# A change to a kernel

A Trainium2 kernel in Tile. Each change is traced through the code before it is run; then its result is given, and at the end why.

## The inputs

From the reference program:

~~~python
D_MODEL = 2048
BATCH = 1
SEQ = 256
DEPTH = 1
GRID_W = 64
MIX_W = D_MODEL
RWKV_W = MIX_W // 2
ATTN_W = MIX_W - RWKV_W
HEAD_DIM = 64
RWKV_HEADS = RWKV_W // HEAD_DIM
ATTN_Q_HEADS = ATTN_W // HEAD_DIM
ATTN_KV_HEADS = 4
KV_GROUPS = ATTN_Q_HEADS // ATTN_KV_HEADS
KV_W = ATTN_KV_HEADS * HEAD_DIM
DECAY_LORA = 96
AAA_LORA = 96
GATE_LORA = 256
GN_EPS = 64e-5
ROPE_THETA = 10000.0
ROPE_AXIS_DIM = HEAD_DIM // 2
Q_BLOCK = 128
NORM_EPS = 1e-6
PEER_HEADS = 8
PEER_KEY_DIM = 256
PEER_HALF = PEER_KEY_DIM // 2
N_KEYS = 128
N_EXPERTS = N_KEYS * N_KEYS
PEER_TOPK = 16
PEER_CHUNK = 128
RWKV_SPLITS = (RWKV_W, 2 * RWKV_W, 3 * RWKV_W,
               3 * RWKV_W + DECAY_LORA, 3 * RWKV_W + 2 * DECAY_LORA,
               3 * RWKV_W + 2 * DECAY_LORA + AAA_LORA, 3 * RWKV_W + 2 * DECAY_LORA + 2 * AAA_LORA)
RWKV_COLS = 3 * RWKV_W + 2 * DECAY_LORA + 2 * AAA_LORA + GATE_LORA
IN_SPLITS = (RWKV_COLS, RWKV_COLS + ATTN_W, RWKV_COLS + ATTN_W + KV_W)
def setup_inputs(seed: int = 0) -> dict:
    key = jax.random.key(seed)
    ks = jax.random.split(key, 32)
    L, D, C = DEPTH, D_MODEL, RWKV_W
    nrm = lambda k, shape, scale: jax.random.normal(k, shape, jnp.float32) * scale
    return {
        "x": nrm(ks[0], (BATCH, SEQ, D), 1.0),
        "w_in": nrm(ks[1], (L, D, IN_COLS), D ** -0.5),
        "mu_prev": jax.random.uniform(ks[2], (L, RWKV_COLS), jnp.float32, 0.0, 0.5),
        "mu_next": jax.random.uniform(ks[3], (L, RWKV_COLS), jnp.float32, 0.0, 0.5),
        "w0": jax.random.uniform(ks[4], (L, 2, C), jnp.float32, -6.0, -1.0),
        "w2": nrm(ks[5], (L, 2, DECAY_LORA, C), 0.5 * DECAY_LORA ** -0.5),
        "a0": nrm(ks[6], (L, 2, C), 0.1),
        "a2": nrm(ks[7], (L, 2, AAA_LORA, C), AAA_LORA ** -0.5),
        "g2": nrm(ks[8], (L, GATE_LORA, C), GATE_LORA ** -0.5),
        "k_k": 0.85 + nrm(ks[9], (L, C), 0.05),
        "k_a": 1.0 + nrm(ks[10], (L, C), 0.05),
        "r_k": nrm(ks[11], (L, RWKV_HEADS, HEAD_DIM), 0.1),
        "lnx_w": 1.0 + nrm(ks[12], (L, C), 0.02),
        "lnx_b": nrm(ks[13], (L, C), 0.01),
        "q_norm_w": 1.0 + nrm(ks[14], (L, HEAD_DIM), 0.02),
        "k_norm_w": 1.0 + nrm(ks[15], (L, HEAD_DIM), 0.02),
        "w_out": nrm(ks[16], (L, MIX_W, D), MIX_W ** -0.5),
        "norm1_w": 1.0 + nrm(ks[17], (L, D), 0.02),
        "norm2_w": 1.0 + nrm(ks[18], (L, D), 0.02),
        "w_pq": nrm(ks[19], (L, D, PEER_HEADS * PEER_KEY_DIM), D ** -0.5),
        "sub_keys": nrm(ks[20], (L, PEER_HEADS, 2, N_KEYS, PEER_HALF), PEER_HALF ** -0.5),
        "u_tab": nrm(ks[21], (L, N_EXPERTS, D), D ** -0.5),
        "v_tab": nrm(ks[22], (L, N_EXPERTS, D), 0.1),
        "normf_w": 1.0 + nrm(ks[23], (D,), 0.02),
    }
def setup_inputs(seed=0):
    import zlib
    import numpy as np
    out = dict(_drawn_inputs(seed))
    spreads = {}
    factors = {'w2': 5.91,
     'a0': 3.881,
     'k_k': 13.094,
     'k_a': 2.672,
     'lnx_w': 32.976,
     'lnx_b': 59.427,
     'q_norm_w': 8.0,
     'k_norm_w': 8.0,
     'norm1_w': 3.825,
     'norm2_w': 34.085,
     'normf_w': 8.29}
    for name, (base, spread) in spreads.items():
        noise = np.random.default_rng([zlib.crc32(name.encode()), seed]).standard_normal(out[name].shape)
        drawn = base * np.exp(spread * noise) if base else spread * noise
        out[name] = __import__('jax').numpy.asarray(drawn.astype(out[name].dtype))
    for name, factor in factors.items():
        out[name] = (out[name] * factor).astype(out[name].dtype)
    return out
~~~

## The kernel

This version passes the check below. Parts that the changes do not touch are left out, as marked.

~~~python
import math
import numpy as np
import concourse.bass as bass
import concourse.tile as tile
from concourse import mybir
F = mybir.dt.float32
R = mybir.dt.float32r
BF = mybir.dt.bfloat16
U32 = mybir.dt.uint32
I32 = mybir.dt.int32
AF = mybir.ActivationFunctionType
OP = mybir.AluOpType
AX = mybir.AxisListType
PSUM = bass.MemoryType.PSUM
DRAM = bass.MemoryType.DRAM
PRM = {}
_o = 0
for _n, _w in (("mp", 30), ("mn", 30), ("w0", 16), ("a0", 16), ("kk", 8), ("ka", 8), ("rk", 8),
               ("lw", 8), ("lb", 8), ("qn", 1), ("kn", 1), ("n1", 16), ("n2", 16)):
    PRM[_n] = (_o, _w)
    _o += _w
NPRM = _o
CST = {}
# ... lines 24 to 28 left out
NCST = _o
RAWB = 4
NSB = 26
AHEAD = 3
ROUTE = 21
IRATE = (3, 4)
STEP = 9999
EXPC = float(np.exp(-0.5))
def constants():
    c = np.zeros((128, NCST), np.float32)
    def put(n, v):
        o, w = CST[n]
        c[:, o:o + w] = v.reshape(128, w)
# ... lines 42 to 51 left out
    put("carry", np.tile((np.arange(256) % 64 != 0).astype(float), (128, 1)))
    rot = np.zeros((128, 128))
    for q in range(128):
        b = q % 32
        if b < 16:
            rot[q + 16, q] = -1.0
        else:
            rot[q - 16, q] = 1.0
    swp = np.zeros((128, 128))
# ... lines 61 to 64 left out
    for q in range(128):
        pos = (t // 64 if (q % 64) < 32 else t % 64).astype(np.float32)
        ang[q] = pos * inv[q % 16]
    put("iota", np.tile(np.arange(128.0), (128, 1)))
    return c, np.concatenate([rot, swp, np.cos(ang), np.sin(ang)], 1).astype(np.float32)
def layout(i):
# ... lines 71 to 84 left out
    def put(n, v):
        a, wd = PRM[n]
        prm[:v.shape[0], a:a + wd] = v
# ... lines 88 to 99 left out
    put("qn", np.tile(f("q_norm_w")[0], 2)[:, None])
    put("kn", np.tile(f("k_norm_w")[0], 2)[:, None])
# ... lines 102 to 106 left out
    o["l2"] = np.ascontiguousarray(l2.transpose(2, 1, 0, 3))
    o["g2"] = np.ascontiguousarray(f("g2")[0].reshape(2, 128, 4, 256).transpose(2, 1, 0, 3))
    o["wout"] = np.ascontiguousarray(f("w_out")[0].reshape(16, 128, 16, 128).transpose(2, 1, 0, 3))
    o["wpq"] = np.ascontiguousarray(f("w_pq")[0].reshape(16, 128, 16, 128).transpose(2, 1, 0, 3))
# ... lines 111 to 115 left out
class Counted:
    def __init__(self, engine):
        self.engine, self.n = engine, 0
    def __getattr__(self, name):
        f = getattr(self.engine, name)
        def run(*args, **kw):
            size = lambda x: math.prod(x.shape[1:]) if hasattr(x, "shape") else 0
            self.n += 60 + max(map(size, args[:2]))
            return f(*args, **kw)
        return run
def body(tc, a, out, dbg={}):
    nc = tc.nc
    V, S, G, T = Counted(nc.vector), nc.scalar, nc.gpsimd, nc.tensor
    open_pools = []
    def pool(name, bufs=1, space=None, side=None):
        kw = {k: v for k, v in (("space", space), ("side", side)) if v is not None}
        if space is None or space == PSUM:
            kw["reuse_waits"] = "tile"
        c = tc.tile_pool(name=name, bufs=bufs, **kw)
        p = c.__enter__()
        open_pools.append((p, c))
        return p
    def close(*ps_):
        for q in ps_:
            i = [x[0] for x in open_pools].index(q)
            open_pools.pop(i)[1].__exit__(None, None, None)
    def tap(name, t):
        if name in dbg:
            nc.sync.dma_start(dbg[name], t)
    def mm(o, l, r, start=True, stop=True):
        T.matmul(o, l, r, start=start, stop=stop, skip_group_check=True)
    def act(o, i, f=AF.Copy, **kw):
        S.activation(o, i, f, **kw)
    def tt(e, o, x, y, op):
        e.tensor_tensor(o, x, y, op=op)
    const = pool("const")
    cst = const.tile([128, NCST], F)
    prm = const.tile([128, NPRM], F)
    nc.sync.dma_start(prm, a["prm"])
    C = lambda n: cst[:, CST[n][0]:CST[n][0] + CST[n][1]]
    Pm = lambda n, j=0, w=1: prm[:, PRM[n][0] + j:PRM[n][0] + j + w]
    ident, ones, bones = C("ident"), C("ones"), C("bones")
    der = const.tile([128, 30 + 16 + 16 + 8 + 8], F)
# ... lines 159 to 170 left out
    rstdb = const.tile([128, 256], F)
    xtp = pool("xtp", side="right")
    def hole(k, shape, dt=F):
        return (xtp if k < 4 else ldp).tile(shape, dt, name=f"h{k}")
    yp = pool("yp", side="right")
    sgl = yp.tile([128, 2, 256], F)
    def mm3(ps, sH, sL, mH, mL, start, stop):
        mm(ps, sH, mH, start, False)
        mm(ps, sH, mL, False, False)
        mm(ps, sL, mH, False, stop)
    def rsqrt(pool_, o, x, n, scale, add, guard=None):
        w = pool_.tile([128, 4, n], F, name=f"rs{n}")
# ... lines 183 to 187 left out
        for it in range(3):
            tt(V, q, y, y, OP.mult)
            tt(V, q, q, h, OP.mult)
            V.scalar_tensor_tensor(o if it == 2 else y, q, 1.5, y, op0=OP.add, op1=OP.mult)
        if guard is not None:
            V.tensor_scalar(o, o, guard, None, op0=OP.min)
    def spread(p, s):
        for b in range(2):
            T.transpose(p[:, b * 128:(b + 1) * 128], s[:, b], ident)
    pp = pool("pp", 2, PSUM)
    ps = pool("ps", 1, PSUM)
    NB = {"pr": 2, "pt": 1, "pc": 3}
    def bank(tag="pr"):
        return ps.tile([128, 512], F, name=tag, bufs=NB[tag])
    def pj(w=256):
        return pp.tile([128, w], F, name="pj")
# ... lines 204 to 207 left out
    def load_piece():
        i = at_["load"]
        raws[i] = stp.tile([128, 8, 128], F, name="raw", bufs=RAWB)
        todo[i][0](raws[i])
        at_["load"] += 1
    def round_piece():
        i = at_["split"]
        H = stp.tile([128, 8, 128], R, name="wH", bufs=AHEAD + 1)
        L = stp.tile([128, 8, 128], R, name="wL", bufs=AHEAD + 1)
        act(H, raws[i])
        hl[i] = (H, L)
        at_["split"] += 1
    def rest_pieces():
        while at_["rest"] < at_["split"]:
            i = at_["rest"]
            H, L = hl[i]
            tt(todo[i][2], L, raws.pop(i), H.bitcast(F), OP.subtract)
            at_["rest"] += 1
    def split_piece():
        round_piece()
        rest_pieces()
    def go(late=False):
        i = at_["use"]
        while at_["load"] < min(len(todo), i + AHEAD + RAWB):
            if at_["load"] >= at_["split"] + RAWB:
                split_piece()
            load_piece()
        while at_["split"] < min(len(todo), i + AHEAD + 1):
            round_piece()
        if not late:
            rest_pieces()
        todo[i][1](*hl.pop(i))
        at_["use"] += 1
    def from_rows(src):
        return lambda raw: nc.sync.dma_start(raw, src)
    tasks, ends = [], []
    def step(late=False):
        now = list(ends)
# ... lines 246 to 249 left out
        if late:
            go(True)
        for t in list(tasks):
            tasks.remove(t)
            if next(t, StopIteration) is not StopIteration:
                tasks.append(t)
            if V.n >= STEP:
                break
        tasks[:0] = now
    xp, done, zs, sgl_, tl_ = {}, set(), {}, [], []
    def x_block(n, c, evict):
        def use(H, L):
            if c == 0:
                xp[n] = bank()[:, :256] if n == 24 else pj()
            for k in range(8):
                mm3(xp[n], H[:, k], L[:, k], xS[:, c + k, 0], xS[:, c + k, 1], c + k == 0, c + k == 15)
            if c:
                ends.append(evict(n, xp.pop(n)))
        return from_rows(a["win"][n, :, c:c + 8, :]), use, V
    def shift(n, p, zs):
        z = pools.get("at2", wk).tile([128, 256], F, name="z", bufs=3)
        tt(V, z, p, rstdb, OP.mult)
        act(zs, z, AF.Identity, scale=c0[:, n:n + 1])
        yield
        V.scalar_tensor_tensor(zs[:, 1:], z[:, :-1], Pm("mp", n), zs[:, 1:], op0=OP.mult, op1=OP.add)
        V.scalar_tensor_tensor(zs[:, :-1], z[:, 1:], Pm("mn", n), zs[:, :-1], op0=OP.mult, op1=OP.add)
    def ev_lora(n, p):
        if n == 24:
            tl_.append(wk.tile([128, 4, 256], F, name="tl"))
        t = tl_[0][:, n - 24] if n < 28 else sgl[:, n - 28]
        yield from shift(n, p, t)
        yield
        if n < 26:
            act(t, t, AF.Tanh)
        if n == 27:
            done.add("tl")
        elif n > 27:
            act(t, t, AF.Tanh, scale=0.5)
            G.tensor_scalar(t, t, 0.5, 0.5, op0=OP.mult, op1=OP.add)
            done.add(n)
    def ev_unit(n, p):
        nm, u, i = "rkv"[n // 8], n % 8 // 2, n % 2
        if i == 0:
            zs[nm, u] = wk.tile([128, 2, 256], F, name="z" + nm, bufs=2)
        yield from shift(n, p, zs[nm, u][:, i])
        done.add((n,))
    def ev_attn(n, p):
        g = (n - 30) // 2
        if g not in zA:
            zA[g] = (at if g in (0, 4) else pools["at2"]).tile([128, 2, 256], F, name=f"zA{g}")
        tt(V, zA[g][:, n % 2], p, rstdb, OP.mult)
        done.add((n,))
        yield
    pv2, vA, zA, pools = [], [], {}, {}
    def v_piece(c):
        def use(H, L):
            if c == 0:
                pv2.extend(pj() for _ in range(2))
                vA.append(at.tile([128, 2, 256], F, name="vA"))
            H, L = (t.rearrange("p (a b) n -> p a (b n)", b=2) for t in (H, L))
# ... lines 310 to 314 left out
            if c == 3:
                for b in range(2):
                    act(vA[0][:, b], pv2[b], AF.Identity, scale=rstd[:, b])
                done.add("V")
        return (lambda raw: nc.sync.dma_start(raw.rearrange("p (a b) n -> p a (b n)", b=2),
                                              a["wv"][:, 4 * c:4 * c + 4, :])), use, V
    def out_attn(n):
        def use(H, L):
            p = pj()
            for k in range(8):
                mm3(p, H[:, k], L[:, k], yS[0][:, 8 + k, 0], yS[0][:, 8 + k, 1], k == 0, k == 7)
            ends.append(add_out([(n, p)]))
        return from_rows(a["wout"][n, :, 8:16, :]), use, V
    def add_out(ps_):
        for n, p in ps_:
            tt(V, x2(n), p, x2(n), OP.add)
        yield
    def two_rows(m, c):
        def load(raw):
            nc.sync.dma_start(raw.rearrange("p (n k) m -> p n k m", n=2),
                              a["wout"][2 * m:2 * m + 2, :, c:c + 4, :].rearrange("n p k m -> p n k m"))
        return load
    def out_scan(m):
        def use(H, L):
            o = []
            for i in range(2):
                p = pj()
                for k in range(4):
                    mm3(p, H[:, 4 * i + k], L[:, 4 * i + k], yS[0][:, k, 0], yS[0][:, k, 1], k == 0, k == 3)
                o.append((2 * m + i, p))
            ends.append(add_out(o))
        return two_rows(m, 0), use, V
    sqs = {}
    def square_sum(n):
        for b in range(2):
            mm(pss[:, b:b + 1], sqs[n][:, b * 128:(b + 1) * 128], ones[:, 0:1], n + b == 3, n == 15)
    def late(m):
        def use(H, L):
            for i in range(2):
                n = 2 * m + i
                p = bank()[:, :256] if n % 2 else pj()
                for k in range(4):
                    mm3(p, H[:, 4 * i + k], L[:, 4 * i + k], yS[0][:, 4 + k, 0], yS[0][:, 4 + k, 1], k == 0, k == 3)
# ... lines 358 to 361 left out
                if n % 4 == 0:
                    sq[0] = s2p.tile([128, 4, 256], F, name="sq", bufs=2)
                act(sq[0][:, n % 4], x2(n), AF.Square)
        return two_rows(m, 4), use, V
    def rest(n):
        V.scalar_tensor_tensor(hh[:, n, 1], x2(n), Pm("n2", n), hh[:, n, 0].bitcast(F), op0=OP.mult, op1=OP.subtract)
        if n % 4 == 3:
            sqs[n] = s2p.tile([128, 256], F, name="sm", bufs=2)
            V.tensor_reduce(sqs[n], sq[0].rearrange("p k t -> p t k"), axis=AX.X, op=OP.add)
    sq = [None]
    LOW = -3.4e38
    qs, qp = {}, {}
    def wide(p, H, L, c):
        for k in range(8):
            mm(p, H[:, k], hh[:, c + k].rearrange("p x t -> p (x t)"), c + k == 0, False)
            mm(p[:, 0:256], L[:, k], hh[:, c + k, 0], False, c + k == 15)
    def query(n, c):
        def use(H, L):
            if c == 0:
                qp[n] = bank() if n % 2 else pj(512)
            wide(qp[n], H, L, c)
            if c:
                p = qp.pop(n)
                qs[n] = s2p.tile([128, 256], F, name="q", bufs=3)
                act(qs[n], p[:, 256:512])
                tt(V, qs[n], p[:, 0:256], qs[n], OP.add)
        return from_rows(a["wpq"][n, :, c:c + 8, :]), use, G
    def top16(vo, io, x, w):
        V.max(vo[:, 0:8], x)
        V.max_index(io[:, 0:8], vo[:, 0:8], x)
        V.match_replace(w, vo[:, 0:8], x, LOW)
        V.max(vo[:, 8:16], w)
        V.max_index(io[:, 8:16], vo[:, 8:16], w)
    scs = {}
    def scores_of(n):
        p = bank("pc").rearrange("p (a b) -> p a b", b=128)
        for b in range(2):
            mm(p[:, b], qs[n][:, b * 128:(b + 1) * 128], skT[:, n])
        scs[n] = skp.tile([128, 2, 128], F, name="sc", bufs=2)
        for b in range(2):
            act(scs[n][:, b], p[:, b], AF.Copy, scale=rstd2[:, b])
    def search(n, b):
        w = skp.tile([128, 128], F, name="mr", bufs=2)
        top16(val[:, b, n], idx[:, b, n], scs[n][:, b], w)
    SX, sp = [], []
    Sb, upp = {}, {}
    def up(i, j, c, eng):
        def use(H, L):
            if c == 0:
                upp[i, j] = bank() if j else pj(512)
            p = upp[i, j]
            wide(p, H, L, c)
            if c:
                if not j:
                    Sb[i] = SX[0][:, i % NSB] if i % NSB < 16 else sp[0].tile([128, 2, 256], F, name="S")
                act(Sb[i][:, j], p[:, 256:512])
                tt(V, Sb[i][:, j], p[:, 0:256], Sb[i][:, j], OP.add)
        return from_rows(a["u"][2 * i + j, :, c:c + 8, :]), use, eng
    pd = {}
    def down(g, dc, e0, eng):
        last = g == 15 and dc == 3
        def part(b, e0, H, L):
            aH, aL = aHL[g]
            t = slice(b * 128, (b + 1) * 128)
            for e in range(2):
                mm3(pd[0][b], aH[:, e0 + e, t], aL[:, e0 + e, t], H[:, e], L[:, e], e0 + e == 0, e0 + e == 7)
        def use(H, L):
            H, L = (t.rearrange("p (e a) b -> p e (a b)", e=2) for t in (H, L))
            if e0 == 0:
                pd[0] = [bank("pc") for _ in range(2)]
            if last and e0 == 4:
                pd[1] = H, L
                return
            for b in range(2):
                if last and e0 == 6:
                    part(b, 4, *pd[1])
                part(b, e0, H, L)
# ... lines 439 to 450 left out
    NQ = len(todo)
    todo += [x_block(n, c, ev_attn) for n in range(32, 38) for c in (0, 8)]
    todo += [x_block(n, c, ev_lora) for n in (28, 29) for c in (0, 8)]
    NX = len(todo)
    todo += [out_attn(n) for n in range(16)]
    NA = len(todo)
    todo += [out_scan(m) for m in range(8)]
    NO = len(todo)
    todo += [late(m) for m in range(8)]
    todo += [query(n, c) for n in range(16) for c in (0, 8)]
    ups = [(i, j, c) for i in range(64) for j in range(2) for c in (0, 8)]
    eng_of = lambda: V if len(todo) % 3 == 0 else G
    for r, (i, j, c) in enumerate(ups[:4 * NSB]):
        todo.append(up(i, j, c, V if 9 <= r < ROUTE + 68 else G))
    for g in range(16):
        for dc in range(4):
            for e0 in range(0, 8, 2):
                todo.append(down(g, dc, e0, eng_of()))
        for x in ups[4 * NSB + 16 * g:4 * NSB + 16 * g + 16]:
            todo.append(up(*x, eng_of()))
    order = tc.manual_schedule(engines={mybir.EngineType.PE, mybir.EngineType.Activation, mybir.EngineType.DVE,
                                        mybir.EngineType.Pool, mybir.EngineType.SP})
    order.__enter__()
    xS = actp.tile([128, 16, 2, 256], R, name="xy")
    yB = pool("yB")
    yb = yB.tile([128, 8, 256], F, name="yb")
    pro = pool("pro", side="right")
    xrs = [pro.tile([128, 4, 256], F, name=f"xr{c}") for c in range(4)]
    def tokens(c):
        for k in range(4):
            n = 4 * c + k
            act(xS[:, n, 0], xrs[c][:, k], AF.Copy, scale=Pm("n1", n))
            V.scalar_tensor_tensor(xS[:, n, 1], xrs[c][:, k], Pm("n1", n), xS[:, n, 0].bitcast(F),
                                   op0=OP.mult, op1=OP.subtract)
    def squares(c):
        sq = pro.tile([128, 4, 256], F, name="xq", bufs=2)
        act(sq, xrs[c], AF.Square)
        sm = pro.tile([128, 256], F, name="xs", bufs=4)
        V.tensor_reduce(sm, sq.rearrange("p k t -> p t k"), axis=AX.X, op=OP.add)
        return sm
    nc.sync.dma_start(xrs[0], a["xT"][:, 0:4, :])
    load_piece()
    for c in range(1, 4):
        nc.sync.dma_start(xrs[c], a["xT"][:, 4 * c:4 * c + 4, :])
        if c > 1:
            load_piece()
    nc.sync.dma_start(cst, a["cst"])
    tokens(0)
    split_piece()
# ... lines 500 to 503 left out
    rstd = const.tile([128, 2, 1], F)
# ... lines 505 to 519 left out
    for b in range(2):
        T.transpose(psb[:, b * 128:(b + 1) * 128], rstd.to_broadcast([128, 2, 128])[:, b], ident)
    act(rstdb, psb)
    step()
    close(pro)
    ldp = pool("ldp", 1, side="right")
    at = pool("at", side="right")
    go()
    step()
    def headsum(pl, sq, s1, scale, add, guard=None, bt="pr"):
        p = bank(bt)[:, :8].rearrange("p (b i h) -> p b i h", b=2, i=2)
        for b in range(2):
            for i in range(2):
                mm(p[:, b, i], sq[:, i, b * 128:(b + 1) * 128], bones[:, 0:128:64], b + i == 0, True)
        rsqrt(pl, s1, p.rearrange("p b i h -> p (b i h)"), 8, scale, add, guard)
    def headspread(s2, s1, bt="pr"):
        p = two(bank(bt))
        for i in range(2):
            for b in range(2):
                T.transpose(p[:, i, b * 128:(b + 1) * 128],
                            s2[:, 4 * b + 2 * i:4 * b + 2 * i + 2].rearrange("p h n -> p (h n)"), ident)
        return p
    def widen(pl, s1, name, bufs=1):
        s2 = pl.tile([128, 8, 64], F, name=name, bufs=bufs)
        act(s2, s1[:, :, None].to_broadcast([128, 8, 64]))
        return s2
    D2 = [dr.tile([4, 128, 4, 8, 64], F, name=f"D{u}") for u in range(4)]
    DV = [dr.tile([4, 128, 4, 64], F, name=f"V{u}") for u in range(4)]
    own = [slice(0, 64), slice(64, 128)]
    oth = own[::-1]
    Ptp = [wk.tile([128, 4, 65], F, name=f"Pt{i}") for i in range(2)]
    for i in range(2):
        V.memset(Ptp[i][:, :, 0:1], 1.0)
    def rev(t, d):
        return t[:, ::-1] if d else t
    c4 = lambda t: t.rearrange("p (c n) -> p c n", n=64)
    bc4 = lambda n, s: C(n)[s, None, :].to_broadcast([C(n)[s].shape[0], 4, C(n).shape[1]])
    ALL = slice(0, 128)
    tri, pcs, kks, ksums, los = {}, {}, {}, {}, {}
    def heads_of(u):
        if u % 2 == 0:
            k = u // 2
            tri[k] = (ldp.tile([128, 32, 32], F, name="L21", bufs=2), ldp.tile([128, 32, 32], F, name="Ld"))
            pcs[k] = ldp.tile([128, 2, 4, 4], F, name="Pc", bufs=2)
        zk = zs["k", u]
        kk = kks[u] = wk.tile([128, 2, 256], F, name="kk", bufs=2)
        kq = ksums[u] = wk.tile([128, 2, 256], F, name="ks", bufs=2)
# ... lines 567 to 570 left out
        s1 = wk.tile([128, 8], F, name="s1")
        headsum(wk, kq, s1, 1.0, 0.0, 1e12)
        yield
        s2 = kq.rearrange("p i t -> p (i t)").rearrange("p (g n) -> p g n", n=64)
        act(s2, s1[:, :, None].to_broadcast([128, 8, 64]))
        yield
        tt(V, kk, kk, headspread(s2, s1), OP.mult)
        done.add(("head", u))
    def all_heads():
        for u in range(4):
            while not ((9 + 2 * u,) in done and (u < 2 or ("P", u - 2) in done)):
                yield
            yield from heads_of(u)
            yield
    def operands(u, i, d):
# ... lines 586 to 588 left out
        tile_ = lambda shape, n: wk.tile(shape, F, name=f"{n}{i}")
# ... lines 590 to 610 left out
        tt(V, av, kk[:, i], av, OP.mult)
        kd = ksum[:, i] if d == 0 else a2
        tt(V, kd, zk[:, i], a2, OP.mult)
        yield
        yield
        while not {(1 + 2 * u,), (17 + 2 * u,)} <= done:
            yield
        zr, zv = zs["r", u], zs["v", u]
        AK = tile_([128, 4, 3, 64], "AK")
# ... lines 620 to 632 left out
        yield
        while turn:
            yield
        turn.add(1)
# ... lines 637 to 651 left out
        for h in range(2):
            act(Vm[oth[h]], p[oth[h], :, h])
        nc.sync.dma_start(DV[u][:, :, ch].rearrange("w p n -> p w n"), Vm)
        yield
        yield
# ... lines 657 to 668 left out
        D = D2[u][:, :, ch].rearrange("c p x n -> p c x n")
        nc.sync.dma_start(D[own[0], :, 0:7], pk[own[0]])
        for x, y in ((slice(0, 1), slice(1, 2)), (slice(1, 2), slice(0, 1)), (slice(2, 7), slice(2, 7))):
            nc.sync.dma_start(D[own[1], :, x], pk[own[1], :, y])
        fin[u] = fin.get(u, 0) + 1
    half, turn = set(), set()
    fin = {}
    def operand_tasks():
        last = {}
        for u in range(4):
            while not (("head", u) in done and "tl" in done):
                yield
            for d in range(2):
                los[u, d] = wk.tile([96, 2, 256], F, name=f"lo{d}")
                nc.sync.dma_start(los[u, d], a["l2"][u][:, d::2])
            for d in range(2):
                for i in range(2):
                    while i in last and last[i] not in half:
                        yield
                    last[i] = (u, i, d)
                    tasks.append(operands(u, i, d))
                    for _ in range(3):
                        yield
    def bonuses():
        for u in range(4):
            while fin.get(u, 0) < 4:
                yield
            ksum, zr, zv = ksums[u], zs["r", u], zs["v", u]
# ... lines 697 to 702 left out
            tt(V, yb[:, 2 * u:2 * u + 2], two(p), zv, OP.mult)
            done.add(("P", u))
    f32 = lambda t: t.rearrange("p a b -> p (a b)")
    inv = {}
    def inverse(k):
        Ld = tri[k][1]
        tt(V, Ld, Ld, C("md")[:, :, None].to_broadcast([128, 32, 32]), OP.mult)
        yield
        Ts = hole(0, [128, 32, 32])
# ... lines 712 to 714 left out
        for r in range(1, 31):
            o = tm[:, :(31 - r) * r].rearrange("p (t c) -> p t c", c=r)
            tt(V, o, Ts[:, r + 1:, r:r + 1].to_broadcast([128, 31 - r, r]),
               Ts[:, r:r + 1, :r].to_broadcast([128, 31 - r, r]), OP.mult)
            tt(V, Ts[:, r + 1:, :r], Ts[:, r + 1:, :r], o, OP.add)
            yield
# ... lines 721 to 727 left out
    def merge(k):
        L21 = tri[k][0]
        T1, T2 = inv[k]
        for j, u in enumerate((2 * k, 2 * k + 1)):
            TT = hole(2, [128, 16, 64])
# ... lines 733 to 754 left out
            for ch in range(4):
                nc.sync.dma_start(D2[u][:, :, ch, 7].rearrange("c p n -> p c n"), TT[:, 4 * ch:4 * ch + 4])
            yield
        done.add(("M", k))
    def inverses():
        for k in range(2):
            while fin.get(2 * k + 1, 0) < 4:
                yield
            rate = IRATE[k]
            for n, _ in enumerate(inverse(k)):
                if n % rate == rate - 1:
                    yield
            yield
            yield from merge(k)
    rope = at.tile([128, 768], F, name="rope")
    nc.sync.dma_start(rope, a["rope"])
    RP = {"rot": rope[:, 0:128], "swp": rope[:, 128:256], "cos": rope[:, 256:512], "sin": rope[:, 512:768]}
    kW = at.tile([128, 2, 256], F, name="kW")
    c2 = lambda n: RP[n][:, None, :].to_broadcast([128, 2, 256])
    def qk_block(n, w):
        z = zA[n]
        q = at.tile([128, 2, 256], F, name="aq")
# ... lines 777 to 779 left out
        s1 = at.tile([128, 8], F, name="s1")
        headsum(at, q, s1, 1.0 / 64, 1e-6)
        yield
        s2 = widen(at, s1, "aq")
        yield
        tt(V, z, z, headspread(s2, s1), OP.mult)
        yield
        p = bank()
        mm(p, RP["rot"], z)
        q = at.tile([128, 2, 256], F, name="aq")
# ... lines 790 to 794 left out
    def all_qk():
        while not {(38,), (39,)} <= done:
            yield
        yield from qk_block(4, Pm("kn"))
# ... lines 799 to 802 left out
        for g in range(4):
            while not {(30 + 2 * g,), (31 + 2 * g,)} <= done:
                yield
            yield from qk_block(g, Pm("qn"))
            done.add(("qk", g))
    pes, pts, sms_, pys = {}, {}, {}, {}
    def scores(e):
        at2 = pools["at2"]
        g, hq = divmod(e, 4)
        i, h = divmod(hq, 2)
        s = slice(64 * h, 64 * h + 64)
        kt = (zA[4] if g % 2 == h else kW)[s, g // 2]
        if hq == 0:
            sms_[g] = at2.tile([128, 2, 4], F, name="sm", bufs=2)
        p = two(bank())
        for b in range(2):
            mm(p[:, b], zA[g][s, i, b * 128:(b + 1) * 128], kt)
        mx = at2.tile([128, 2], F, name="mx", bufs=2)
        V.tensor_reduce(mx, p, axis=AX.X, op=OP.max)
        V.tensor_scalar(mx, mx, -0.125, None, op0=OP.mult)
        pes[e] = at2.tile([128, 2, 256], F, name="pe", bufs=2)
        for b in range(2):
            act(pes[e][:, b], p[:, b], AF.Exp, scale=0.125, bias=mx[:, b:b + 1],
                accum_out=sms_[g][:, b, hq:hq + 1])
    def turned(e):
        p = two(bank())
        pe = pes.pop(e)
        for sb in range(2):
            for b in range(2):
                T.transpose(p[:, sb, b * 128:(b + 1) * 128], pe[:, b, sb * 128:(sb + 1) * 128], ident)
        pts[e] = pools["at2"].tile([128, 2, 256], F, name="pt", bufs=2)
        act(pts[e], p)
    def values(e):
        g, hq = divmod(e, 4)
        if hq == 0:
            pys[g] = bank("pt").rearrange("p (b a n) -> p b a n", a=4, n=64)
        py, pt = pys[g], pts.pop(e)
        for b in range(2):
            for sb in range(2):
                mm(py[:, b, hq], pt[:, sb, b * 128:(b + 1) * 128], vA[0][:, sb, g * 64:(g + 1) * 64],
                   sb == 0, sb == 1)
        if hq == 3:
            yA[g] = zA[g].rearrange("p b (a n) -> p b a n", n=64)
            V.reciprocal(sms_[g], sms_[g])
            tt(V, yA[g], py, sms_[g][:, :, :, None].to_broadcast([128, 2, 4, 64]), OP.mult)
    yA = {}
    def attend():
        while not ("at2" in pools and "V" in done and ("qk", 0) in done):
            yield
        for e in range(18):
            g, hq = divmod(e, 4)
            if e > 1:
                values(e - 2)
            if 0 < e < 17:
                turned(e - 1)
            if e < 16:
                while ("qk", g) not in done:
                    yield
                scores(e)
            yield
    def attended():
        for g in range(4):
            while not (g in yA and yS):
                yield
            y = yA[g].rearrange("p b a n -> p b (a n)")
            p = two(bank())
            for j in range(2):
                for b in range(2):
                    T.transpose(p[:, j, b * 128:(b + 1) * 128], y[:, b, j * 128:(j + 1) * 128], ident)
            s = slice(8 + 2 * g, 10 + 2 * g)
            act(yS[0][:, s, 0], p)
            tt(V, yS[0][:, s, 1], p, yS[0][:, s, 0].bitcast(F), OP.subtract)
            yield
        done.add("A")
    QD = nc.scalar
    heads8 = [(j, ch, h) for j in range(2) for ch in range(4) for h in range(2)]
    p8 = lambda: bank("pc").rearrange("p (j c n) -> p j c n", j=2, c=4)
    def chunk_load(us, c):
        PK = [pools["ck"].tile([128, 4, 8, 64], F, name="PK", bufs=4) for _ in us]
        VV = pools["ck"].tile([128, 2, 4, 2, 64], F, name="VV", bufs=2)
        for j, u in enumerate(us):
            QD.dma_start(PK[j], D2[u][c])
            for h in range(2):
                QD.dma_start(VV[oth[h], j, :, h], DV[u][(c + h) % 4, oth[h]])
        return PK, VV
    first = {}
    def chain(k):
        us, Pc = (2 * k, 2 * k + 1), pcs[k]
        rwc = pools["rwc"]
        heads = heads8
        y = ldp.tile([128, 32, 32], F, name="L21", bufs=2)
        y = y.rearrange("p (j i a) b -> p j i (a b)", j=2, i=2).rearrange("p j i (c n) -> p j i c n", n=64)
        N = None
        nxt = first.pop(k) if k in first else chunk_load(us, 0)
        yield
        for c in range(4):
            PK, VV = nxt
            if c < 3:
                nxt = chunk_load(us, c + 1)
            elif k == 0 and ("M", 1) in done:
                first[1] = chunk_load((2, 3), 0)
            pX = p8()
            for j, ch, h in heads:
                r = ALL if c else oth[h]
                mm(pX[own[h], j, ch], PK[j][r, ch, h], VV[r, j, ch, h])
            X = rwc.tile([128, 2, 4, 64], F, name="X")
            act(X, pX)
            yield
            pY = p8()
            if c:
                for j, ch, h in heads:
                    mm(pY[own[h], j, ch], N[own[h], j, ch], PK[j][own[h], ch, 6], j + ch == 0, False)
            pU = p8()
            for j, ch, h in heads:
                mm(pU[own[h], j, ch], PK[j][own[h], ch, 7], X[own[h], j, ch])
            act(VV[own[0], :, :, 0], pU[own[0]], AF.Copy, scale=-1.0)
            V.tensor_scalar(VV[own[1], :, :, 1], pU[own[1]], -1.0, None, op0=OP.mult)
            yield
            if c < 3:
                pN = p8()
                for j, ch, h in heads:
                    mm(pN[own[h], j, ch], PK[j][:, ch, 4 + h], VV[:, j, ch, h])
                N2 = rwc.tile([128, 2, 4, 64], F, name="N", bufs=2)
                pcb = Pc[:, :, :, c:c + 1].to_broadcast([128, 2, 4, 64])
                if c:
                    tt(V, N2, pN, N, OP.add)
                tt(V, N2, N2 if c else pN, pcb, OP.mult)
                N = N2
                for h in range(2):
                    V.tensor_copy(nxt[1][own[h], :, :, h], N[own[h]])
            for j, ch, h in heads:
                mm(pY[own[h], j, ch], VV[:, j, ch, h], PK[j][:, ch, 2 + h], not c, True)
            yf, yw = y[:, :, :, c], y[:, :, :, 3 - c, ::-1]
            if c < 2:
                act(yf, pY[:, :, 0:2])
                act(yw, pY[:, :, 2:4])
            else:
                tt(V, yf, pY[:, :, 0:2], yf, OP.add)
                tt(V, yw, pY[:, :, 2:4], yw, OP.add)
            yield
        es = [epilogue(u, y[:, j].rearrange("p a c n -> p a (c n)")) for j, u in enumerate(us)]
        for _ in es[0]:
            next(es[1], None)
            yield
        for _ in es[1]:
            pass
        done.add(("C", k))
    def epilogue(u, y):
        rwc = pools["rwc"]
        j_ = u % 2
        g2 = rwc.tile([128, 2, 256], F, name=f"g2{j_}")
        nc.sync.dma_start(g2, a["g2"][u])
        p = bank("pc")
        mm(p, bones, y)
        V.scalar_tensor_tensor(y, two(p), -1.0 / 64, y, op0=OP.mult, op1=OP.add)
        q = rwc.tile([128, 2, 256], F, name="N", bufs=2)
        act(q, y, AF.Square)
        yield
        s1 = rwc.tile([128, 8], F, name=f"s1{j_}")
        headsum(rwc, q, s1, 1.0 / 64, 64e-5, bt="pc")
        s2 = widen(rwc, s1, "N", 2)
        yield
        tt(V, y, y, headspread(s2, s1, bt="pc"), OP.mult)
        for i in range(2):
            j = 2 * u + i
            act(y[:, i], y[:, i], AF.Identity, scale=Pm("lw", j), bias=Pm("lb", j))
        while not (yS and {28, 29} <= done):
            yield
        p = bank("pc")
        for i in range(2):
            for k in range(2):
                mm(p[:, i * 256:(i + 1) * 256], g2[:, k, i * 128:(i + 1) * 128], sgl[:, k], k == 0, k == 1)
        gt = rwc.tile([128, 2, 256], F, name=f"g2{j_}")
        act(gt, two(p))
        yield
        tt(V, y, y, yb[:, 2 * u:2 * u + 2], OP.add)
        tt(V, y, y, gt, OP.mult)
        s = slice(2 * u, 2 * u + 2)
        act(yS[0][:, s, 0], y)
        tt(V, yS[0][:, s, 1], y, yS[0][:, s, 0].bitcast(F), OP.subtract)
    def chains():
        for k in range(2):
            while not (("M", k) in done and "ck" in pools):
                yield
            yield from chain(k)
    x2T = []
    x2 = lambda n: x2T[n // 4][:, n % 4]
    yS = []
    def reorder():
        while ("P", 3) not in done:
            yield
        close(wk)
        pools["at2"] = pool("at2", side="right")
        pools["rwc"] = pool("rwc", 1)
        pools["ck"] = pool("ck")
        while ("M", 1) not in done:
            yield
        for k in range(4):
            x2T.append(hole(k, [128, 4, 256]))
            nc.sync.dma_start(x2T[k], a["xT"][:, 4 * k:4 * k + 4])
    tasks += [all_heads(), operand_tasks(), bonuses(), inverses(), reorder(), all_qk(), attend(), attended(), chains()]
    slots = 0
    while at_["use"] < NO or ("C", 1) not in done:
        i = at_["use"]
        ok = i < NO
        if i == NX and not yS:
            yS.append(actp.tile([128, 16, 2, 256], R, name="xy"))
        if NX <= i < NA:
            ok = "A" in done and bool(x2T)
        elif NA <= i < NO:
            ok = ("C", 0) in done
        for u in range(2, 4):
            if 8 + 12 * u < i < NX and ("P", u - 2) not in done:
                ok = False
        if NQ < i < NX and "at2" not in pools:
            ok = False
        slots += 1
        if "at2" in pools and i < NX and slots % 2:
            ok = False
        step(ok)
        rest_pieces()
    step()
    close(pools["ck"], pools["rwc"], pools["at2"], at, ldp, yB)
    close(yp)
    accp = pool("accp", side="right")
    hhp = pool("hhp", side="right")
    hh = hhp.tile([128, 16, 2, 256], R, name="hh")
    tk = pool("tk", side="right")
    skp = pool("skp", side="right")
    s2p = pool("s2p", side="right")
    pss = bank("pc")
    skT = skp.tile([128, 16, 128], F, name="skT")
    val = tk.tile([128, 2, 16, 16], F, name="val")
    idx = tk.tile([128, 2, 16, 16], U32, name="idx")
    for m in range(8):
        go()
        if m in (4, 6):
            square_sum(2 * m - 5)
    nc.sync.dma_start(skT, a["sk"])
    rstd2 = const.tile([128, 2, 1], F)
    rb2 = const.tile([128, 256], F, name="rstdb")
    cds, heads = {}, []
    best = tk.tile([128, 2, 8, 16], F, name="best")
    bix = tk.tile([128, 2, 8, 16], U32, name="bix")
    def sums(h, b):
        v, w = val[:, b, 2 * h], val[:, b, 2 * h + 1]
        cd = cds[h, b] = tk.tile([128, 80], F, name="cd", bufs=3)
        act(cd[:, 0:16], w, AF.Identity, bias=v[:, 0:1])
        for i in range(1, 8):
            act(cd[:, 8 + 8 * i:16 + 8 * i], w[:, 0:8], AF.Identity, bias=v[:, i:i + 1])
        act(cd[:, 72:80], v[:, 8:16], AF.Identity, bias=w[:, 0:1])
    def second():
        for h, b in list(cds):
            w = tk.tile([128, 80], F, name="mr2", bufs=2)
            top16(best[:, b, h], bix[:, b, h], cds.pop((h, b)), w)
        if heads:
            sums(*heads.pop(0))
    def find(n, b):
        search(n, b)
        if n % 2:
            heads.append((n // 2, b))
    for n in range(16):
        go()
# ... lines 1066 to 1076 left out
        if n == 2:
            psb = bank("pc")[:, :256]
            spread(psb, rstd2.to_broadcast([128, 2, 128]))
            act(rb2, psb)
        if n > 1:
            scores_of(n - 2)
            find(n - 2, 0)
    hk = accp.tile([128, 3, 256], F, name="hk")
    ees = [tk.tile([128, 3, 128], F, name="ee", bufs=2) for _ in range(2)]
    acc = accp.tile([128, 2, 2048], F, name="acc")
    SX.append(actp.tile([128, 16, 2, 256], F, name="xy"))
    def turn(b, c):
        p = bank("pc")
        for j in range(4):
            T.transpose(p[:, j * 128:(j + 1) * 128], x2T[c][:, j, b * 128:(b + 1) * 128], ident)
        act(acc[:, b, c * 512:(c + 1) * 512], p)
    def route(b):
        gt = ees[b][:, 2].rearrange("p (h k) -> p h k", h=8)
        tt(V, gt, best[:, b], best[:, b, :, 0:1].to_broadcast([128, 8, 16]), OP.subtract)
        act(gt, gt, AF.Exp)
        yield
        gs = tk.tile([128, 8], F, name="gs")
        V.tensor_reduce(gs, gt, axis=AX.X, op=OP.add)
        V.reciprocal(gs, gs)
        tt(V, gt, gt, gs[:, :, None].to_broadcast([128, 8, 16]), OP.mult)
        yield
        bx = bix[:, b].rearrange("p h k -> p (h k)")
        row, col = (tk.tile([128, 128], U32, name=n) for n in ("row", "col"))
        V.tensor_scalar(row, bx, 3, None, op0=OP.logical_shift_right)
        V.tensor_scalar(col, bx, 7, None, op0=OP.bitwise_and)
        mx, i0, g8 = (tk.tile([128, 128], F, name=n) for n in ("mx", "i0", "g8"))
# ... lines 1108 to 1112 left out
        ix = [tk.tile([128, 8, 16], BF, name=f"ix{x}") for x in range(2)]
# ... lines 1114 to 1120 left out
        for x in range(2):
            oh = tk.tile([128, 8, 16, 16], BF, name="oh", bufs=2)
            tt(V, oh, ix[x][:, :, None, :].to_broadcast([128, 8, 16, 16]),
               rows[:, None].to_broadcast([128, 8, 16, 16]), OP.is_equal)
            yield
            tt(V, oh, oh, exs[b, x], OP.mult)
# ... lines 1127 to 1132 left out
    def numbers(b, x):
        exs[b, x] = tk.tile([128, 8, 16, 16], BF, name="ex", bufs=2)
        act(exs[b, x], idx[:, b].rearrange("p (h x) k -> p h x k", x=2)[:, :, x, :, None].to_broadcast([128, 8, 16, 16]))
    def route_end(b):
        p = bank("pc").rearrange("p (a b) -> p a b", b=128)
        for x in range(3):
            T.transpose(p[:, x], ees[b][:, x], ident)
        act(hk[:, :, b * 128:(b + 1) * 128], p[:, 0:3])
    rows = tk.tile([128, 16, 16], BF, name="rows")
    act(rows, C("iota")[:, 0:16, None].to_broadcast([128, 16, 16]))
    shift = tk.tile([128, 3], F, name="shift")
    for i, v in enumerate((-72.0, -1.0, 8.0)):
        G.memset(shift[:, i:i + 1], v)
    def both():
        for b in range(2):
            yield from route(b)
    parts = both()
    for r in range(ROUTE):
        go()
        second()
        if r == 0:
            find(13, 1)
            scores_of(14)
        elif r < 3:
            find(14, r - 1)
            if r == 1:
                scores_of(15)
        elif r < 5:
            find(15, r - 3)
        elif r < 7:
            numbers(0, r - 5)
        else:
            for _ in range(1 + (r % 2 or r > 15)):
                next(parts, 0)
            if r in (12, 14):
                numbers(1, r // 2 - 6)
        if r > 4 and r % 2 == 0:
            turn((r - 6) // 8, (r - 6) % 8 // 2)
        if r == 15:
# ... lines 1172 to 1178 left out
    close(s2p, skp, tk)
    sp.append(pool("sp", NSB - 16))
    gp = pool("gp", side="right")
    gdr = pool("gdr", 1, DRAM)
    gd = gdr.tile([16, 128, 128, 16], F, name="gd")
    oo, gcs = {}, {}
    def hot(x):
        o1 = gp.tile([128, 4, 128], F, name="o1", bufs=3)
        o2 = gp.tile([128, 4, 128], F, name="o2", bufs=3)
        tt(V, o1, C("iota")[:, None, :].to_broadcast([128, 4, 128]),
           hk[:, 0, 4 * x:4 * x + 4, None].to_broadcast([128, 4, 128]), OP.is_equal)
        for j in range(4):
            V.tensor_scalar(o2[:, j], C("iota"), hk[:, 1, 4 * x + j:4 * x + j + 1], hk[:, 2, 4 * x + j:4 * x + j + 1],
                            op0=OP.is_equal, op1=OP.mult)
        oo[x] = o1, o2
    def gate(x):
        c, q = divmod(x, 4)
        if q == 0:
            gcs[c] = gp.tile([128, 128, 16], F, name="gc", bufs=2)
        o1, o2 = oo.pop(x)
        p = bank("pc").rearrange("p (a b) -> p a b", b=128)
        for j in range(4):
            mm(p[:, j], o1[:, j], o2[:, j])
        act(gcs[c][:, :, 4 * q:4 * q + 4].rearrange("p e t -> p t e"), p)
        if q == 3:
            nc.sync.dma_start(gd[c], gcs.pop(c))
    hot(0)
    go()
# ... lines 1207 to 1214 left out
    ss = fp.tile([128, 2, 4], F, name="ss")
    nfb = []
    gs, aHL = {}, {}
    def finish(b, c, o):
        fq = sp[0].tile([128, 512], F, name="S")
# ... lines 1220 to 1223 left out
        fo = sp[0].tile([128, 512], F, name="S")
        tt(V, fo, o, nfb[c], OP.mult)
        rf = fp.tile([128, 1], F, name=f"rf{b}")
# ... lines 1227 to 1230 left out
        V.tensor_scalar(acc[:, b, :1536], acc[:, b, :1536], rf, None, op0=OP.mult)
        nc.sync.dma_start(out[b * 128:(b + 1) * 128, :1536], acc[:, b, :1536])
    def gate_load(g):
        gs[g] = [hole(2 * (g % 2) + k, [128, 8, 8, 16]) for k in range(2)]
        for k in range(2):
            nc.sync.dma_start(gs[g][k], gd[8 * k:8 * k + 8, :, 8 * g:8 * g + 8, :].rearrange("c p e t -> p c e t"))
    def norm(g, q):
        tt(V, Sb[4 * g + q], Sb[4 * g + q], rb2[:, None].to_broadcast([128, 2, 256]), OP.mult)
    def gelu(g, q):
        act(Sb[4 * g + q], Sb[4 * g + q], AF.Gelu)
    def weigh(g, q):
        s = Sb[4 * g + q]
        for k in range(2):
            sv = s[:, :, k * 128:(k + 1) * 128].rearrange("p j (c t) -> p j c t", t=16)
            tt(V, sv, sv, gs[g][k][:, :, 2 * q:2 * q + 2].rearrange("p c j t -> p j c t"), OP.mult)
    def round_(g, q):
        if q == 0:
            aHL[g] = [ep.tile([128, 8, 256], R, name=n, bufs=2) for n in ("aH", "aL")]
        act(aHL[g][0][:, 2 * q:2 * q + 2], Sb[4 * g + q])
    def remain(g, q):
        aH, aL = aHL[g]
        tt(V, aL[:, 2 * q:2 * q + 2], Sb.pop(4 * g + q), aH[:, 2 * q:2 * q + 2].bitcast(F), OP.subtract)
    def ready(g):
        for q in range(5):
# ... lines 1255 to 1282 left out
    gate_load(1)
    while at_["use"] < NO + 40 + 4 * NSB:
        go()
    for g in range(16):
        nxt = ready(g + 1) if g < 15 else iter(())
        for r in range(16):
            go()
            if r > 7 or g < 15 and 4 * NSB + 16 * g >= 256:
                next(nxt, 0)
        if 4 * NSB + 16 * g < 256:
            for r in range(min(16, 256 - 4 * NSB - 16 * g)):
                go()
                next(nxt, 0)
        for _ in nxt:
            pass
        if g < 14:
            gate_load(g + 2)
        if g == 10:
            for c in range(4):
                nfb.append(sp[0].tile([128, 512], F, name="S"))
                nc.sync.dma_start(nfb[c],
                                  a["nf"][:, c * 512:(c + 1) * 512].to_broadcast([128, 512]))
    order.__exit__(None, None, None)
    close(*[x[0] for x in open_pools[::-1]])
def kernel(**inputs):
    import concourse.bacc as bacc
    from concourse.bass_utils import run_bass_kernel_spmd
    arrays = layout(inputs)
    nc = bacc.Bacc("TRN2", target_bir_lowering=False, num_devices=1)
    aps = {n: nc.dram_tensor(n, v.shape, mybir.dt.from_np(v.dtype), kind="ExternalInput").ap()
           for n, v in arrays.items()}
    out = nc.dram_tensor("out", (256, 2048), F, kind="ExternalOutput").ap()
    with tile.TileContext(nc, schedule_with_timeline_sim=True) as tc:
        body(tc, aps, out)
    r = run_bass_kernel_spmd(nc, [arrays], core_ids=[0])
    return r.results[0]["out"].reshape(1, 256, 2048)
~~~

## The check

Each version is built for the chip and then run in the instruction-level simulator with its race detector on. The run must end, and the outputs must be finite and agree with the reference within bounds. A version can fail by a data race, a semaphore race, a deadlock, NaN or inf, wrong values, a read of memory that it has not written, or a refusal by the build. The simulator fills memory that was never written with NaN and refuses most reads of bytes that still belong to an earlier tile. Tile gives a tile its slot at its first write; tiles of one tag take their slots in the order in which the code first writes them, while other ready work may be reordered; a deadlock over slots is found when the kernel is built.

## Change 1, to the kernel above

~~~diff
--- before.py
+++ after.py
@@ -885,7 +885,6 @@
             for h in range(2):
                 QD.dma_start(VV[oth[h], j, :, h], DV[u][(c + h) % 4, oth[h]])
         return PK, VV
-    first = {}
     def chain(k):
         us, Pc = (2 * k, 2 * k + 1), pcs[k]
         rwc = pools["rwc"]
@@ -893,14 +892,12 @@
         y = ldp.tile([128, 32, 32], F, name="L21", bufs=2)
         y = y.rearrange("p (j i a) b -> p j i (a b)", j=2, i=2).rearrange("p j i (c n) -> p j i c n", n=64)
         N = None
-        nxt = first.pop(k) if k in first else chunk_load(us, 0)
+        nxt = chunk_load(us, 0)
         yield
         for c in range(4):
             PK, VV = nxt
             if c < 3:
                 nxt = chunk_load(us, c + 1)
-            elif k == 0 and ("M", 1) in done:
-                first[1] = chunk_load((2, 3), 0)
             pX = p8()
             for j, ch, h in heads:
                 r = ALL if c else oth[h]
@@ -940,7 +937,11 @@
                 tt(V, yf, pY[:, :, 0:2], yf, OP.add)
                 tt(V, yw, pY[:, :, 2:4], yw, OP.add)
             yield
+        tasks.append(close_chain(k, us, y))
+    def close_chain(k, us, y):
         es = [epilogue(u, y[:, j].rearrange("p a c n -> p a (c n)")) for j, u in enumerate(us)]
+        while k and ("C", 0) not in done:
+            yield
         for _ in es[0]:
             next(es[1], None)
             yield
@@ -950,22 +951,25 @@
     def epilogue(u, y):
         rwc = pools["rwc"]
         j_ = u % 2
-        g2 = rwc.tile([128, 2, 256], F, name=f"g2{j_}")
-        nc.sync.dma_start(g2, a["g2"][u])
         p = bank("pc")
         mm(p, bones, y)
         V.scalar_tensor_tensor(y, two(p), -1.0 / 64, y, op0=OP.mult, op1=OP.add)
-        q = rwc.tile([128, 2, 256], F, name="N", bufs=2)
+        q = rwc.tile([128, 2, 256], F, name=f"g2{j_}")
         act(q, y, AF.Square)
         yield
         s1 = rwc.tile([128, 8], F, name=f"s1{j_}")
         headsum(rwc, q, s1, 1.0 / 64, 64e-5, bt="pc")
-        s2 = widen(rwc, s1, "N", 2)
+        s2 = q.rearrange("p i t -> p (i t)").rearrange("p (g n) -> p g n", n=64)
+        act(s2, s1[:, :, None].to_broadcast([128, 8, 64]))
         yield
         tt(V, y, y, headspread(s2, s1, bt="pc"), OP.mult)
         for i in range(2):
             j = 2 * u + i
             act(y[:, i], y[:, i], AF.Identity, scale=Pm("lw", j), bias=Pm("lb", j))
+        g2 = rwc.tile([128, 2, 256], F, name=f"g2{j_}")
+        nc.sync.dma_start(g2, a["g2"][u])
+        yield
+        yield
         while not (yS and {28, 29} <= done):
             yield
         p = bank("pc")
~~~

### Trace

1. Hunks in order.
 - (a) `first = {}` goes, and so do `first.pop(k)` and the `elif` prefetch. `nxt = chunk_load(us, 0)` stands alone. Tags PK (4 slots) and VV (2 slots) in `ck`.
 - (b) The end of `chain` becomes `tasks.append(close_chain(k, us, y))`. The new generator `close_chain` builds the two epilogues, and for k=1 first waits for `("C", 0)`. It touches y (tag L21 in `ldp`, 2 slots) and bank tag pc (3 slots).
 - (c) In `epilogue` the g2 load moves from the top to after the scale/bias activation. `q` changes from tag N to tag `g2{j_}` (1 slot). `s2` becomes a view of `q` instead of a `widen` tile. Two yields are added.

2. Hunk (a): can any reader still want `first`? The printed uses were in `chain` only, and both are gone. For k=0 the load order is chunk 0 at entry, then chunks 1, 2, 3 at c=0, 1, 2. Each chunk takes two PK and one VV, so at c=2 chunks 2 and 3 are live: 4 PK, 2 VV. At c=3 nothing is loaded.
 - Chain 1's chunk 0 is loaded after chain 0's last segment. It takes chunk 2's slots, whose last matmuls are earlier on the PE queue. It needs D2[2], D2[3], DV[2] and DV[3] written. `chains` holds at `while not (("M", k) in done and "ck" in pools)`, and ("M", 1) is set after the TT stores are issued, so the loads are written after all stores. Tile orders DRAM tile accesses. The prefetch is lost, but no data changes.

3. Hunk (b), task list. `step` walks `list(tasks)`, removes one, runs it, and appends it if it has not ended. An append from inside `next(t, ...)` adds to the live list, not to the copy, so close_chain(0) runs from the next step on. `operand_tasks` uses the same form with `operands`. After the append, `chain(0)` returns and `chains` goes on to k=1 in the same call if M1 is done; otherwise it yields there.

4. Is `("C", k)` still set in time and only once? It is the tail of the moved code, after both epilogues. `while k and ("C", 0) not in done` parses as k and (not in), so k=0 does not wait. close_chain(0) does not depend on chain 1, so there is no cycle. The main loop runs while `("C", 1) not in done`, so pools `ck`, `rwc`, `ldp` and `yB` close only after the second epilogue has been issued. `out_scan` reads yS columns 0..3 under `("C", 0) in done`, which follows u=0, 1. `late` reads columns 4..7 after the loop, following u=2, 3.

5. Could `for _ in es[1]: pass` spin for ever on the yS wait? es[0] and es[1] move together, one segment each per step. When es[0] ends it has passed `yS and {28, 29} <= done`, and these never become false, so es[1] gets through. yS is made by the main loop at `i == NX`, with no condition on C. Nothing waits in a ring.

6. y and tag L21. The order of first writes is tri[0], tri[1], y0, y1 on two slots. y0 takes tri[0]'s slot after merge(0); y1 takes tri[1]'s after merge(1), since chain 1 starts behind ("M", 1). Now y0 is still read by epilogue 0 while chain 1 writes y1. Does y1 need y0's slot? No: y0 holds one slot and merge(1) has released the other. There is no fifth tile of that tag.

7. PSUM bank tag pc, the real new overlap. Previously epilogue and chain never alternated; now epilogue 0 runs between chain 1's segments. At c=1: pX is written and read by `act(X, pX)`, then yield. pY is started by the N matmuls and stays open, pU is written and read by ACT and DVE, then yield. pN is written and read, pY is finished and evicted.
 - Across the second yield only pY is live. The epilogue then takes p for u=0 and p for u=1, each read in its own segment by `V.scalar_tensor_tensor`. Later segments take a headsum bank (read by `rsqrt`, partly left out), a headspread bank and the gate bank, each consumed in the segment that writes it. At most two banks circulate beside pY.
 - With three slots given out of a free pool at first write, es0's p takes pX's or pU's bank, es1's p another freed one, and pN one more. Every wait is on an earlier instruction. Only a strict rotation would make es1's p wait for pY, and the slot rule is a free pool.
 - At c=0 the object pY is created early but first written after pN, so it is not held at all. At c=3 there is no pN.

8. Accumulation across the interleave. pY stays open while another bank receives `start=True`. The Trainium skill's PSUM page limits `first_mm` clearing to the bank that contains the output, and a pc tile is 512 fp32, a whole bank. Nothing else is written into pY's bank, so its bits survive.

9. Hunk (c), tag `g2{j_}` with one slot. Order for j_=0: q (u=0), g2, gt, then q, g2, gt for u=2.
 - q is written by Square, read by headsum's matmuls, rewritten through s2, and read by the transposes in headspread. g2's DMA is its tag's next first write and waits for those transposes, all earlier in the code.
 - gt is written by `act(gt, two(p))`, after p's matmuls have read g2. The second round begins only after C0, which follows `tt(V, y, y, gt, OP.mult)`. u=0 and u=1 have separate tags.

10. Could the g2 DMA, waiting on the SP queue, block a weight load that PE needs before those transposes? The transposes precede the DMA in program order, and PE work ahead of them uses weights loaded earlier still. The wait therefore points backwards.

11. Shapes: q [128,2,256] flattens to 512 and regroups as [128,8,64], which is what `widen` gave; `heads_of` prints the identical view. The overwrite of q waits for headsum, since s2 depends on s1. Tag s1{j_} recurs only after C0. g2 is fully written by its DMA before the gate matmul reads it.

12. Tag N now serves only N2: two slots, N(c) and N(c+1). Chain 1's first N takes a slot whose readers in chain 0 have finished. X has one slot and is used by chains alone, which are serial. No pool gains a tag or a larger tile, so space is unchanged.

13. yb is read for u=0..3 after bonuses wrote it: `reorder` waits on ("P", 3) before it makes `ck`, and chains wait on `ck`. Parts of `step`, `rsqrt` and `merge` are left out; nothing above depends on a guess at them.

14. Weighing: no fault was found. The riskiest access is the epilogue's pc banks between chain 1's open pY and its pN. It closes because every epilogue bank is consumed in its own segment and `NB` gives pc three slots. The residual risk is a slot deadlock there. The forecast is that the version will pass.

Verdict before the run: it passes the check (chance of passing: 85 in 100).

### Result

The version passed the check.

## Why change 1 passed

A near version deadlocked:

~~~text
DeadlockException: Deadlock detected!
Tile g20_6042 (needed by I-6043, InstActivation from kernel.py::148) is waiting for a slot of tag 'g20' (without tag= or offset=, a tile's tag is its name) of pool 'rwc' (bufs=1); all of that tag's slots are held by g20_5384.
If the tiles on a line above must be live at the same time, raise bufs= for their tag or give some of them another tag.
  line 1317, in kernel: with tile.TileContext(nc, schedule_with_timeline_sim=True) as tc:
~~~

From that version to this one:

~~~diff
--- before.py
+++ after.py
@@ -941,4 +941,6 @@
     def close_chain(k, us, y):
         es = [epilogue(u, y[:, j].rearrange("p a c n -> p a (c n)")) for j, u in enumerate(us)]
+        while k and ("C", 0) not in done:
+            yield
         for _ in es[0]:
             next(es[1], None)
~~~

The place most easily broken is tag `g20`, with one slot in pool `rwc`. `epilogue` for u=0 writes three tiles to it in turn: `q`, the late-loaded `g2`, and `gt`. It stops before the matmul that reads `g2`, at `while not (yS and {28, 29} <= done)`. `yS` is appended only when `i == NX`, so this stop can outlast chain 1, which no longer waits for the epilogue.

The near version lacked `while k and ("C", 0) not in done`. `close_chain(1)` then ran into its first segment, and u=2 (`j_ = u % 2` gives 0 again) asked for `g20` through `act(q, y, AF.Square)`. The message shows exactly that kind of request: an Activation needs `g20_6042` while `g20_5384` holds the only slot. Likely `g20_5384` is the `g2` of u=0 and `g20_6042` the `q` of u=2; the message names neither.

On that reading, the matmul that would free the slot is traced behind the waiting Square, because `epilogue` for u=0 is still stopped; the engines are under `tc.manual_schedule`. The rule that follows is that, when all of a tag's slots are held, one must be released by work that does not itself wait behind the new tile's first write, as work traced later can under `tc.manual_schedule`.

The added wait holds u=2 and u=3 back until `done.add(("C", k))` for k=0, after both `gt` tiles are read. `close_chain(0)` waits on nothing of chain 1, so the wait closes no cycle.

On a chip. No chip run of this version is shown, and a pass in the simulator leaves that open.

The trace in hindsight. The forecast was right. Step 9 decided it: it lists `q`, `g2`, `gt` on one slot and says the second round begins only after C0; steps 4 and 5 show that wait forms no ring. Step 14 ranks the `pc` banks as the riskiest access, but the near version's run shows `g20` as the place that breaks; step 9 had closed it. The result settles the residual doubt about a slot deadlock on `pc`, for this build. Step 7 leans on the left-out part of `rsqrt` for when headsum's bank is read.

To carry over. When an epilogue becomes its own task beside the next chain, check each one-slot tag that successive epilogues share, and find the wait that keeps the later one's first write behind the earlier one's last read, above all where the earlier can stall holding the slot.
